# A change to a kernel

A Trainium2 kernel in Tile. Each change is traced through the code before it is run; then its result is given, and at the end why.

## The inputs

From the reference program:

~~~python
D_MODEL = 1024
BATCH = 1
SEQ = 128
DEPTH = 2
DEC_BATCH = 1
DEC_SEQ = 512
PAST_LEN = 256
GRID_W = 64
D_FF = 2816
N_MOD = 9
NORM_EPS = 1e-6
CHUNK = 128
D_SSM = 256
SSM_HEADS = 4
SSM_HEAD_DIM = 64
SSM_STATE = 128
SSM_GROUPS = 2
SSM_CONV = 3
SSM_CONV_CH = D_SSM + 2 * SSM_GROUPS * SSM_STATE
SSM_IN = D_SSM + SSM_CONV_CH + 2 * SSM_HEADS
D_HY = 256
HY_ORDER = 2
HY_CONV = 3
HY_BANDS = 16
HY_EMB = 1 + 2 * HY_BANDS
HY_HIDDEN = 64
HY_FAST_DECAY = 0.3
HY_SLOW_DECAY = 1.5
HY_TARGET = 1e-2
HY_IN = (HY_ORDER + 1) * D_HY
HY_FILT = 2 * HY_ORDER * D_HY
D_RET = 256
RET_HEADS = 4
RET_HEAD_DIM = 64
RET_IN = 4 * D_RET
ATT_HEADS = 4
ATT_KV_HEADS = 2
HEAD_DIM = 64
D_ATT = ATT_HEADS * HEAD_DIM
ATT_IN = D_ATT + 2 * ATT_KV_HEADS * HEAD_DIM
WINDOW = 128
ATT_BLOCK = 128
ROPE_BASE = 10000.0
D_MIX = D_SSM + D_HY + D_RET + D_ATT
D_IN = SSM_IN + HY_IN + RET_IN + ATT_IN
kernel_name = 'hybrid_ssd_hyena_retention_swa_prefix_trunk'
~~~

The reference program's inputs, by name, type and shape:

~~~text
x_prompt: float32 [1, 128, 1024]
x_sample: float32 [1, 512, 1024]
cache_k: float32 [1, 2, 256, 2, 64]
cache_v: float32 [1, 2, 256, 2, 64]
state_ssd: float32 [1, 2, 2, 4, 128, 64]
state_ret: float32 [1, 2, 2, 4, 64, 64]
c: float32 [1, 1024]
c_ctx: float32 [1024]
w_mod: float32 [2, 1024, 9216]
b_mod: float32 [2, 9216]
norm_w: float32 [2, 3, 1024]
ffn_w_in: float32 [2, 2, 1024, 5632]
ffn_w_out: float32 [2, 2, 2816, 1024]
mix_w_in: float32 [2, 1024, 3336]
mix_w_out: float32 [2, 1024, 1024]
ssd_conv_w: float32 [2, 3, 768]
ssd_conv_b: float32 [2, 768]
ssd_dt_bias: float32 [2, 2, 4]
ssd_a_log: float32 [2, 2, 4]
ssd_d: float32 [2, 4]
ssd_norm_w: float32 [2, 256]
hy_conv_w: float32 [2, 3, 768]
hy_conv_b: float32 [2, 768]
hy_w1: float32 [2, 33, 64]
hy_b1: float32 [2, 64]
hy_w2: float32 [2, 64, 64]
hy_b2: float32 [2, 64]
hy_w3: float32 [2, 64, 1024]
hy_freq: float32 [2, 64]
hy_bias: float32 [2, 2, 256]
ret_decay_logit: float32 [2, 2, 4]
ret_gn_w: float32 [2, 256]
attn_q_norm: float32 [2, 64]
attn_k_norm: float32 [2, 64]
attn_sink: float32 [2, 4]
~~~

## The kernel

This version passes the check below. Parts that the changes do not touch are left out, as marked.

~~~python
import math
from contextlib import ExitStack, contextmanager
import numpy as np
import concourse.bass as bass
import concourse.tile as tile
from concourse import mybir
from concourse.masks import make_identity
F32 = mybir.dt.float32
F32R = mybir.dt.float32r
AF = mybir.ActivationFunctionType
ALU = mybir.AluOpType
AX = mybir.AxisListType
PSUM = bass.MemoryType.PSUM
ADD, SUB, MUL, MAX, MIN, POW = ALU.add, ALU.subtract, ALU.mult, ALU.max, ALU.min, ALU.pow
NL = 2
EPS = 1e-6
NEG = -1.0e30
GCOLS = ((0, 128, 0), (128, 320, 1)), ((0, 320, 1),)
FFN_CHUNKS = (5, 5, 5, 4, 3), (4, 4, 4, 4, 3, 3)
KMAIN = 19
def coff(c):
    return 0 if c == 0 else 129 + 128 * (c - 1)
class PCols:
    def __init__(self):
        self.n = 0
        for name, w in (
            ("norm_w", 24), ("b_mod", 72), ("ssd_cw", 18), ("ssd_cb", 6), ("hy_cw", 18), ("hy_cb", 6),
            ("ssd_nw", 2), ("gn_w", 2), ("dt_bias", 1), ("hy_b1", 1), ("hy_b2", 1), ("hy_fr", 1),
            ("a_log", 8), ("d_skip", 4), ("sink", 4), ("dlog", 8), ("dlog2", 4),
        ):
            setattr(self, name, slice(self.n, self.n + w))
            self.n += w
PC = PCols()
_c1 = 6.28125
_c2 = math.floor((2.0 * math.pi - _c1) * 2.0**21) / 2.0**21
TWO_PI = (_c1, _c2, 2.0 * math.pi - _c1 - _c2)
class Trunk:
    def __init__(self, ctx, tc, I, O, tap=None):
        self.ctx, self.tc, self.nc, self.I, self.O = ctx, tc, tc.nc, I, O
        self.tap = tap or (lambda name, ap: None)
    def tt(self, out, a, b, op):
        self.nc.vector.tensor_tensor(out, a, b, op=op)
    def ts(self, out, a, s1, op0, s2=None, op1=None):
        if s2 is None:
            self.nc.vector.tensor_scalar(out, a, s1, None, op0=op0)
        else:
            self.nc.vector.tensor_scalar(out, a, s1, s2, op0=op0, op1=op1)
    def stt(self, out, a, s, b, op0, op1):
        self.nc.vector.scalar_tensor_tensor(out, a, s, b, op0=op0, op1=op1)
    def act(self, out, in_, f, **k):
        self.nc.scalar.activation(out, in_, f, **k)
    def acopy(self, out, in_):
        self.nc.scalar.copy(out, in_)
    def ccopy(self, out, in_):
        if CGACT:
            self.acopy(out, in_)
        else:
            self.nc.vector.tensor_copy(out, in_)
    def dma(self, out, in_):
        self.nc.sync.dma_start(out=out, in_=in_)
    def mm(self, out, lhsT, rhs, start=True, stop=True, **k):
        return self.nc.tensor.matmul(out, lhsT=lhsT, rhs=rhs, start=start, stop=stop, **k)
    def tr(self, out, in_):
        n = in_.shape[0]
        b = in_.base_partition()
        self.nc.tensor.transpose(out, in_, self.ident[b : b + n, b : b + n])
    def mx(self, *shape):
        t = self.mxp.tile([128, 512], F32, tag="mx", name="mx")
        return self.shaped(t, shape)
    @staticmethod
    def shaped(t, shape):
        n = int(np.prod(shape))
        t = t[:, :n]
        if len(shape) == 2:
            t = t.rearrange("p (a b) -> p a b", a=shape[0])
        elif len(shape) == 3:
            t = t.rearrange("p (a b c) -> p a b c", a=shape[0], b=shape[1])
        elif len(shape) == 4:
            t = t.rearrange("p (a b c d) -> p a b c d", a=shape[0], b=shape[1], c=shape[2])
        return t
    def small(self, shape, tag, bufs=2, dt=F32):
        return self.sp.tile(shape, dt, tag=tag, name=tag, bufs=bufs)
    def rsqrt(self, out, in_, scale):
        n = in_.shape[0]
        w = int(np.prod(in_.shape[1:]))
        v = self.small([128, 8], "rsq", bufs=4)
        self.ts(v[:n, :w], in_, scale, MUL, EPS, ADD)
        self.nc.gpsimd.tensor_tensor(out, v[:n, :w], self.mhalf[:n, :w], op=POW)
    def setup(self):
        tc, nc, ctx, I = self.tc, self.nc, self.ctx, self.I
        pool = lambda name, bufs=1, **k: ctx.enter_context(tc.tile_pool(name=name, bufs=bufs, **k))
# ... lines 92 to 99 left out
        self.ident = cp.tile([128, 128], F32, name="ident")
        make_identity(nc, self.ident)
        self.ones = cp.tile([128, 128], F32, name="ones")
        nc.gpsimd.memset(self.ones, 1.0)
        self.mhalf = cp.tile([128, 8], F32, name="mhalf")
        nc.gpsimd.memset(self.mhalf, -0.5)
        self.sel = cp.tile([128, 2], F32, name="sel")
        self.dma(self.sel, I["sel"])
        cond = cp.tile([128, 8, 2], F32, name="cond")
# ... lines 109 to 113 left out
        for li in range(NL):
            t = cp.tile([128, PC.n], F32, name=f"par{li}")
# ... lines 116 to 118 left out
        self.hw = [[cp.tile([128, 8, 322 if g == 0 else 320], F32R, name=f"h{p}{g}") for g in range(2)] for p in "hl"]
        self.hh, self.hl = ([[self.hw[p][g][:, m, 0:320] for g in range(2)] for m in range(8)] for p in range(2))
        self.mod = [cp.tile([128, 72, 2], F32, name=f"mod{li}") for li in range(NL)]
        self.sc = [cp.tile([128, 3, 8, 2], F32, name=f"sc{li}") for li in range(NL)]
        self.gate = [cp.tile([128, 3, 8, 2], F32, name=f"gate{li}") for li in range(NL)]
    def ring(self, name, n=640, dt=F32):
        return self.ringp.tile([128, n], dt, tag="ring", name=name)
    def xnew(self):
        t = [self.ring(f"x{m}") for m in range(8)]
        self.x = [[t[m][:, 320 * g : 320 * g + 320] for g in range(2)] for m in range(8)]
    def xload(self, src, behind=False):
        for g in range(2):
            for m in range(8):
                i = self.nc.sync.dma_start(out=self.x[m][g], in_=src[m, :, g * 320 : (g + 1) * 320])
                if behind:
                    self.tc.keep_in_program_order(i)
    def xspill(self, li, g):
        if g == 0:
            self.xd = self.drp.tile([8, 128, 640], F32, name=f"xd{li}")
        for m in range(8):
            self.dma(self.xd[m, :, g * 320 : (g + 1) * 320], self.x[m][g])
    def setup_mix(self, cp):
        I = self.I
        self.tri = cp.tile([128, 2, 128], F32, name="tri")
        self.dma(self.tri, I["tri"])
        self.amask = cp.tile([128, 640], F32, name="amask")
        self.dma(self.amask, I["amask"])
        self.rope = cp.tile([128, 2, 4, 64], F32, name="rope")
        self.dma(self.rope, I["rope"])
        self.lag = cp.tile([128, 2, 128], F32, name="lag")
        self.dma(self.lag, I["lag"])
        self.ramp = cp.tile([128, 4], F32, name="ramp")
        self.dma(self.ramp, I["ramp"])
    @contextmanager
    def tmp(self):
        with self.tc.tile_pool(name="tmp", bufs=2, side="right", reuse_waits="tile") as self.tp:
            yield
    def modulation_start(self, li, idx, pool, blocks=range(4)):
        pm = self.par[li]
        for cb in blocks:
            cb += 4 * idx
            ps = self.mx(256)
            for kh in range(2):
                raw = pool.tile([128, 1024], F32, tag="wms", name="wms", bufs=WMS)
# ... lines 163 to 166 left out
            row = pool.tile([128, 256], F32, tag="modrow", name="modrow", bufs=2)
# ... lines 168 to 174 left out
    def mod_finish(self, li, idx, first, count):
        pm = self.par[li]
        m = self.mod[li][:, 8 * idx + first : 8 * idx + first + count, :]
        n, what = divmod(idx, 3)
        if what == 1:
            nw = pm[:, PC.norm_w][:, 8 * n + first : 8 * n + first + count].unsqueeze(2).to_broadcast([128, count, 2])
            self.stt(self.sc[li][:, n, first : first + count], m, 1.0, nw, ADD, MUL)
        elif what == 2:
            self.ts(self.gate[li][:, n, first : first + count], m, 1.0 if n == 1 else 0.5, MUL)
    def condb_start(self, pool):
        cb = pool.tile([128, 2, 1024], F32, name="condb", bufs=1)
        for j in range(4):
            row = self.ring("condrow")[:1, :512]
            self.dma(row, self.I["condr"][j : j + 1])
            ps = self.mx(512)
            self.mm(ps, self.ones[0:1, :], row)
            self.act(cb[:, j // 2, 512 * (j % 2) : 512 * (j % 2) + 512], ps, AF.Silu)
        return cb
    def modulation(self, todo, pool, tiles=range(8), bufs=2, pin=False, cb=None):
        nc = self.nc
        if cb is None:
            cb = pool.tile([128, 2, 1024], F32, name="condb", bufs=1)
            self.dma(cb, self.I["condb"])
            self.act(cb, cb, AF.Silu)
        for li, idx in todo:
            for mt in tiles:
                mt += 8 * idx
                raw = pool.tile([128, 1024], F32, tag="wm", name="wm", bufs=bufs)
                self.dma(raw, self.I["wmodT"][li, mt])
                for st in range(2):
                    junk = pool.tile([128, 1024], mybir.dt.bfloat16, tag="wmj", name="wmj", bufs=1)
                    i = self.modpiece(junk, raw, cb[:, st], self.mod[li][:, mt, st : st + 1])
                    if pin:
                        self.tc.keep_in_program_order(i)
                        if st == 0:
                            yield
                self.tt(self.mod[li][:, mt], self.mod[li][:, mt],
                        self.par[li][:, PC.b_mod][:, mt : mt + 1].to_broadcast([128, 2]), ADD)
                if idx % 3 == 1:
                    self.mod_finish(li, idx, mt - 8 * idx, 1)
                elif mt == 8 * idx + 7:
                    self.mod_finish(li, idx, 0, 8)
                yield
    def modpiece(self, junk, raw, cb, out):
        return self.nc.vector.tensor_tensor_reduce(junk, raw, cb, 1.0, 0.0, op0=MUL, op1=ADD, accum_out=out)
    def square(self, m, g, adder=None):
        if m == 0 and g not in self.ssum:
            self.ssum[g] = self.tp.tile([128, 320], F32, tag="nsum", name="nsum", bufs=2), set()
        s, seen = self.ssum[g]
        if m in seen:
            return
        seen.add(m)
        if m == 0:
            self.act(s, self.x[m][g], AF.Square)
        else:
            sq = self.tp.tile([128, 320], F32, tag="nt", name="nsq", bufs=2)
            self.act(sq, self.x[m][g], AF.Square)
            (adder or (self.nc.vector if g and m > 5 else self.nc.gpsimd)).tensor_tensor(s, s, sq, op=ADD)
    def norm_stats(self, g, adder, pin):
# ... lines 234 to 243 left out
        dg = self.tp.tile([128, 320], F32, tag="nt", name="ndg", bufs=2)[:64].rearrange("p (a b) -> p a b", a=5)
# ... lines 245 to 248 left out
        return pb
    def shifts(self, li, n):
        sh = self.mod[li][:, 24 * n : 24 * n + 8, :]
        self.acopy(self.hw[0][0][:, :, 320:322], sh)
        self.tt(self.hw[1][0][:, :, 320:322], sh, self.hw[0][0][:, :, 320:322].bitcast(F32), SUB)
    def norm(self, li, n, g, adder=None, pin=False):
        pb = self.norm_stats(g, adder or self.nc.gpsimd, pin)
        yield
        for m in range(0, 8, 2):
            t = self.ring("nx").rearrange("p (a b) -> p a b", a=2)
            for i in range(2):
                for a, b, st in GCOLS[g]:
                    self.stt(t[:, i, a:b], self.x[m + i][g][:, a:b], self.sc[li][:, n, m + i, st : st + 1], pb[:, a:b], MUL, MUL)
            hi = self.hw[0][g][:, m : m + 2, 0:320]
            self.acopy(hi, t)
            self.tt(self.hw[1][g][:, m : m + 2, 0:320], t, hi.bitcast(F32), SUB)
    def norm7(self, li, n, g):
        pb = self.norm_stats(g, self.nc.gpsimd, False)
        yield
        self.V[g] = []
        for m in range(0, 8, 2):
            t = self.ring("nv").rearrange("p (a b) -> p a b", a=2)
            for i in range(2):
                for a, b, st in GCOLS[g]:
                    self.stt(t[:, i, a:b], self.x[m + i][g][:, a:b], self.sc[li][:, n, m + i, st : st + 1], pb[:, a:b], MUL, MUL)
                    self.act(t[:, i, a:b], t[:, i, a:b], AF.Identity, bias=self.mod[li][:, 24 * n + m + i, st : st + 1])
            self.split(self.hw[0][g][:, m : m + 2, 0:320], self.hw[1][g][:, m : m + 2, 0:320], t)
            self.V[g].append(t)
    def sums(self, j):
        b11, b21, b12, b22 = (self.V[g][j + 2 * i] for g in range(2) for i in range(2))
        T = lambda p, i: self.T[p][:, 2 * j : 2 * j + 2, i]
        self.tt(b11, b12, b11, SUB)
        self.tt(b12, b12, b22, SUB)
        self.split(T(0, 0), T(1, 0), b12)
        self.tt(b22, b22, b11, SUB)
        self.split(T(0, 1), T(1, 1), b22)
        self.tt(b21, b21, b22, SUB)
        self.split(T(0, 2), T(1, 2), b21)
    def split(self, hi, lo, t):
        self.acopy(hi, t)
        self.tt(lo, t, hi.bitcast(F32), SUB)
    def rawload(self, src, n):
        raw = self.wp.tile([128, 1024], F32, tag="raw", name="raw", bufs=RB)[:, :n]
        self.dma(raw, src)
        return raw
    def wload(self, src, n):
        return self.wsplit(self.rawload(src, n))
    def wsplit(self, t):
        n = int(np.prod(t.shape[1:]))
        hi = self.wp.tile([128, 1024], F32R, tag="hi", name="hi", bufs=WB)[:, :n]
        lo = self.wp.tile([128, 1024], F32R, tag="lo", name="lo", bufs=WB)[:, :n]
        self.acopy(hi, t)
        self.tt(lo, t, hi.bitcast(F32), SUB)
        return hi, lo
    def mm3(self, ps, parts):
        last = len(parts) - 1
        for k, (wh, wl, h, l) in enumerate(parts):
            self.mm(ps, wh, h, start=k == 0, stop=False)
            self.mm(ps, wh, l, start=False, stop=False)
            self.mm(ps, wl, h, start=False, stop=k == last)
    def unit(self, w, g, M=128, shifts=True):
        n = 322 if shifts and g == 0 else 320
        ps = self.mmp.tile([128, 512], F32, tag="mm", name="mm")[:M, :n]
        hi, lo = w
        self.mm3(ps, [(hi[:, k * M : (k + 1) * M], lo[:, k * M : (k + 1) * M],
                       self.hw[0][g][:, k, :n], self.hw[1][g][:, k, :n]) for k in range(8)])
        return ps
    def factor(self, which):
        if which in ("B11", "B21", "B22", "T1"):
            o, g = {"B11": (0, 0), "B21": (4, 0), "T1": (0, 1), "B22": (4, 1)}[which]
            return [(self.hh[j + o][g], self.hl[j + o][g]) for j in range(4)]
        return [[self.T[p][:, j, ("T3", "T2", "T4").index(which)] for p in range(2)] for j in range(4)]
    def product(self, ps, w, half, which, first, last):
        for j, (h, l) in enumerate(self.factor(which)):
            c = slice(512 * half + 128 * j, 512 * half + 128 * j + 128)
            k = {} if first else {"skip_group_check": True}
            self.mm(ps, w[0][:, c], h, start=first and j == 0, stop=False, **k)
            self.mm(ps, w[0][:, c], l, start=False, stop=False, **k)
            self.mm(ps, w[1][:, c], h, start=False, stop=j == 3, **k)
    def accumulate(self, li, n, m, g, ps):
        for a, b, st in GCOLS[g]:
            xs = self.x[m][g][:, a:b]
            self.stt(xs, ps[:, a:b], self.gate[li][:, n, m, st : st + 1], xs, MUL, ADD)
    def ffn(self, li, w, todo, rate, after_group, ahead=()):
        I, n = self.I, 2 * w
        ff = 0
        with self.tc.tile_pool(name="ffn", bufs=2, side="right", reuse_waits="tile") as mp, self.tmp(), \
                self.tc.tile_pool(name="mods", bufs=1, side="right", reuse_waits="tile") as modp:
            mods = self.modulation(todo, modp, bufs=MBUF, pin=PIN) if todo else iter(())
            credit = 0.0
            for ci, nk in enumerate(FFN_CHUNKS[0]):
                G = []
                for f in range(ff, ff + nk):
                    wg, wu = (ahead[i] if 2 * f + i < len(ahead) else self.wload(I["ffnin"][li, w, 2 * f + i], 1024)
                              for i in range(2))
                    gh = self.ring("gh", 640, F32R)
                    gl = self.ring("gl", 640, F32R)
                    for g in range(2):
                        c = slice(320 * g, 320 * g + 320)
                        pg = self.unit(wg, g)
                        if g == 0:
                            cg = mp.tile([128, 2, 2], F32, tag="cg", name="cg", bufs=3)
                            self.ccopy(cg[:, 0], pg[:, 320:322])
                        t = mp.tile([128, 320], F32, tag="sg", name="sg", bufs=3)
# ... lines 353 to 357 left out
                        p = mp.tile([128, 320], F32, tag="gu", name="gu")
# ... lines 359 to 361 left out
                        self.tt(gl[:, c], p, gh[:, c].bitcast(F32), SUB)
                        credit += 2.0 if ci == 0 else rate
                        while credit >= 1.0:
                            next(mods, None)
                            credit -= 1.0
                    G.append([(gh[:, 320 * g : 320 * g + 320], gl[:, 320 * g : 320 * g + 320]) for g in range(2)])
                if ci == len(FFN_CHUNKS[0]) - 1:
                    for _ in mods:
                        pass
                if ci < len(FFN_CHUNKS[0]) - 1:
                    for m in range(8):
                        hi, lo = self.wload(I["ffnoutA"][li, w, m, :, ff * 128 : (ff + nk) * 128], nk * 128)
                        for g in range(2):
                            ps = self.mmp.tile([128, 512], F32, tag="mm", name="mm")[:, :320]
                            self.mm3(ps, [(hi[:, k * 128 : (k + 1) * 128], lo[:, k * 128 : (k + 1) * 128]) + G[k][g]
                                          for k in range(nk)])
                            self.accumulate(li, n, m, g, ps)
                        next(mods, None)
                else:
                    ws = [self.wload(I["ffnoutB"][li, w, b], 1024) for b in range(3)]
                    for g in range(2):
                        for m in range(8):
                            if g and m == NPOS:
                                next(done, None)
                            ps = self.mmp.tile([128, 512], F32, tag="mm", name="mm")[:, :320]
                            parts = []
                            for k in range(nk):
                                b, j = divmod(m * nk + k, 8)
                                parts.append((ws[b][0][:, j * 128 : (j + 1) * 128],
                                              ws[b][1][:, j * 128 : (j + 1) * 128]) + G[k][g])
# ... lines 392 to 394 left out
                        if g:
                            next(done, None)
                        done = after_group(g)
                        next(done, None)
                    next(done, None)
                ff += nk
    def quad(self, li, w, f, sp, mp, halves):
        nc = self.nc
        gate, up = (self.rawload(self.I["ffnin"][li, w, 2 * f + i], 1024) for i in range(2))
        a11, a12, a21, a22 = gate[:, :512], gate[:, 512:], up[:, :512], up[:, 512:]
        sa = sp.tile([128, 2, 512], F32, tag="sa", name="sa", bufs=1)
        sb = sp.tile([128, 2, 512], F32, tag="sb", name="sb", bufs=SB)
        add = self.tt
        ab = self.wsplit(gate)
        add(sa[:, 0], a21, a11, SUB)
        add(sb[:, 0], a21, a22, ADD)
        add(sa[:, 1], sb[:, 0], a11, SUB)
        add(sb[:, 1], a12, sa[:, 1], SUB)
        new = lambda pool, tag, name: pool.tile([128, 512], F32, tag=tag, name=name)[:, :320]
        A, B, C = new(self.mmp, "mm", "mm"), new(self.mxp, "mx", "mb"), new(self.mxp, "mx", "mc")
        sg = mp.tile([128, 640], F32, tag="sg", name="sg", bufs=2)
        def copied(ps, name):
            t = mp.tile([128, 320], F32, tag="cp", name=name, bufs=CB)
            self.acopy(t, ps)
            return t
        self.product(B, ab, 1, "B21", True, True)
        self.product(A, ab, 0, "B11", True, False)
        p1 = copied(A, "p1")
        self.tt(sg[:, :320], B, p1, ADD)
        self.act(sg[:, :320], sg[:, :320], AF.Silu)
        wa = self.wsplit(sa.rearrange("p a b -> p (a b)"))
        self.product(C, wa, 0, "T3", True, False)
        p7 = copied(C, "p7")
        yield
        w4 = self.wsplit(a22)
        self.product(A, wa, 1, "T2", False, False)
        q = copied(A, "q")
        self.product(C, w4, 0, "T4", False, True)
        self.tt(q, C, q, ADD)
        self.tt(sg[:, :320], q, sg[:, :320], MUL)
        gh = self.ring("gh", 640, F32R)
        gl = self.ring("gl", 640, F32R)
        if halves:
            self.split(gh[:, :320], gl[:, :320], sg[:, :320])
        yield
        wb = self.wsplit(sb.rearrange("p a b -> p (a b)"))
        self.product(A, wb, 0, "T1", False, False)
        self.tt(p7, A, p7, ADD)
        yield
        self.product(A, wb, 1, "B22", False, True)
        self.act(sg[:, 320:], A, AF.Silu)
        self.tt(sg[:, 320:], p7, sg[:, 320:], MUL)
        o = 320 if halves else 0
        self.split(gh[:, o:], gl[:, o:], sg[:, o:])
        self.G.append([(gh[:, 320 * g : 320 * g + 320], gl[:, 320 * g : 320 * g + 320]) for g in range(2)])
    def ffn7(self, li, w, todo, rate, after_group):
        I, n = self.I, 2 * w
        pool = lambda name: self.tc.tile_pool(name=name, bufs=2, side="right", reuse_waits="tile")
        with pool("ws") as sp, pool("ffn") as mp, pool("mods") as modp, self.tmp():
            mods = self.modulation(todo, modp, bufs=MBUF, pin=PIN) if todo else iter(())
            credit = 0.0
            self.G = []
            def finish(q):
                for _ in q:
                    pass
            def down(ff, nk):
                G, self.G = self.G[:nk], self.G[nk:]
                for m in range(8):
                    hi, lo = self.wload(I["ffnoutA"][li, w, m, :, ff * 128 : (ff + nk) * 128], nk * 128)
                    for g in range(2):
                        ps = self.mmp.tile([128, 512], F32, tag="mm", name="mm")[:, :320]
                        self.mm3(ps, [(hi[:, k * 128 : (k + 1) * 128], lo[:, k * 128 : (k + 1) * 128]) + G[k][g]
                                      for k in range(nk)])
                        self.accumulate(li, n, m, g, ps)
                    next(mods, None)
            def direct(f):
                ws = [self.wload(I["ffnin"][li, w, 2 * f + i], 1024) for i in range(2)]
                sg = mp.tile([128, 640], F32, tag="sg", name="sg", bufs=2)
                gh = self.ring("gh", 640, F32R)
                gl = self.ring("gl", 640, F32R)
                for g in range(2):
                    c = slice(320 * g, 320 * g + 320)
                    self.act(sg[:, c], self.unit(ws[0], g, shifts=False), AF.Silu)
                    self.tt(sg[:, c], self.unit(ws[1], g, shifts=False), sg[:, c], MUL)
                    self.split(gh[:, c], gl[:, c], sg[:, c])
                self.G.append([(gh[:, 320 * g : 320 * g + 320], gl[:, 320 * g : 320 * g + 320]) for g in range(2)])
            for f in range(NDIR):
# ... lines 482 to 484 left out
            for j in range(2):
                self.split(self.hw[0][1][:, 2 * j : 2 * j + 2, 0:320], self.hw[1][1][:, 2 * j : 2 * j + 2, 0:320], self.V[0][j])
            ends = [sum(FFN_CHUNKS[1][: i + 1]) for i in range(len(FFN_CHUNKS[1]))]
            prev = None
            for f in range(NDIR, 22):
                q = self.quad(li, w, f, sp, mp, f == 21)
                next(q)
                if prev is not None:
                    next(prev)
                next(q)
                if prev is not None:
                    finish(prev)
                    if f in ends:
                        ci = ends.index(f)
                        down(f - FFN_CHUNKS[1][ci], FFN_CHUNKS[1][ci])
                prev = q
                credit += rate
                while credit >= 1.0:
                    next(mods, None)
                    credit -= 1.0
            finish(prev)
            for _ in mods:
                pass
            nk = FFN_CHUNKS[1][-1]
            ws = [self.wload(I["ffnoutB"][li, w, b], 1024) for b in range(3)]
            G = self.G
            for g in range(2):
                for m in range(8):
                    if g and m == NPOS:
                        next(done, None)
                    ps = self.mmp.tile([128, 512], F32, tag="mm", name="mm")[:, :320]
                    parts = []
                    for k in range(nk):
                        b, j = divmod(m * nk + k, 8)
                        parts.append((ws[b][0][:, j * 128 : (j + 1) * 128],
                                      ws[b][1][:, j * 128 : (j + 1) * 128]) + G[k][g])
                    self.mm3(ps, parts)
                    self.accumulate(li, n, m, g, ps)
                    if li + 1 < NL:
                        self.square(m, g)
                if g:
                    next(done, None)
                done = after_group(g)
                next(done, None)
            next(done, None)
    def sin(self, pool, a, ps, b, fr):
        n, L = a.shape
        k = pool.tile([64, 512], F32, tag="sk", name="sk")[:, :L]
        self.ts(a, ps, b, ADD, fr, MUL)
        magic = 12582912.0
        self.ts(k, a, 1.0 / (2.0 * math.pi), MUL, magic, ADD)
        self.ts(k, k, magic, SUB)
        for c in TWO_PI:
            self.stt(a, k, -c, a, MUL, ADD)
        self.ts(a, a, 3.1415925, MIN, -3.1415925, MAX)
        self.act(a, a, AF.Sin)
    def load_tables(self, pool, names=("fe", "fo", "ie")):
        I = self.I
        t = {}
        for n in names:
            t[n] = pool.tile([128, 2, 2, 256], F32, name=f"tab_{n}")
            self.dma(t[n], I["tab_" + n])
        n = 4 if "ie" in names else 2
        t["c"] = pool.tile([128, n, 128], F32, name="tab_c")
        self.dma(t["c"], I["tab_c"][:, :n])
        return t
    def filters(self, layers):
        nc, I = self.nc, self.I
        out = {}
        with self.tc.tile_pool(name="filt", bufs=1, reuse_waits="tile") as p:
            feats = p.tile([33, 640], F32, name="feats")
            self.dma(feats, I["feats"])
            W1, W2 = {}, {}
            for li in layers:
                W1[li] = p.tile([33, 64], F32, name="w1")
                self.dma(W1[li], I["hy_w1"][li])
                W2[li] = p.tile([64, 64], F32, name="w2")
                self.dma(W2[li], I["hy_w2"][li])
            tab = self.load_tables(p, ("fe", "fo"))
            win = p.tile([128, 5, 256], F32, name="win")
            self.dma(win, I["win"])
            for li in layers:
                pm = self.par[li]
                ks = self.drp.tile([2, 2, 128, 2, 2, 2, 128], F32, name=f"kern_s{li}")
                kc = self.drp.tile([2, 128, 2, 256], F32, name=f"kern_c{li}")
                out[li] = ks, kc
                b1, b2, fr = (pm[:64, s] for s in (PC.hy_b1, PC.hy_b2, PC.hy_fr))
                for L, f0 in ((512, 128), (128, 0)):
                    ps = self.mx(L)
                    self.mm(ps[:64], W1[li], feats[:, f0 : f0 + L])
                    h1 = p.tile([65, 512], F32, tag="h", name="h1", bufs=2)[:, :L]
# ... lines 576 to 578 left out
                    h2 = p.tile([65, 512], F32, tag="h", name="h2", bufs=2)[:, :L]
# ... lines 580 to 583 left out
                    for o in range(2):
                        w3 = p.tile([65, 512], F32, tag="w3", name="w3", bufs=1)
                        self.dma(w3, I["hy_w3"][li, o])
                        S = [p.tile([128, 4, 256], F32, tag=f"pm{j}", name=f"pm{j}")[:, :nt] for j in range(2)]
                        for t in range(nt):
# ... lines 589 to 595 left out
                            hw = p.tile([128, 2, 256], F32, tag="hw", name="hw", bufs=1)
# ... lines 597 to 602 left out
                        if L == 512:
                            for c in range(2):
                                for kt in range(2):
                                    kout = p.tile([128, 2, 256], F32, tag="kout", name="kout")
# ... lines 607 to 611 left out
                                    ev = p.tile([128, 256], F32, tag="kev", name="kev", bufs=1)
# ... lines 613 to 620 left out
                        else:
# ... lines 622 to 624 left out
                            kco = p.tile([128, 2, 256], F32, tag="kout", name="kco")
# ... lines 626 to 628 left out
    def evacuate(self, ps, g, out, cg, func=AF.Identity):
        if g == 0:
            self.ccopy(cg, ps[:, 320:322])
        for a, b, st in GCOLS[g]:
            self.act(out(320 * g + a, 320 * g + b), ps[:, a:b], func, bias=cg[:, st : st + 1])
    def mix_unit(self, li, i, func=AF.Identity):
        w = self.wload(self.I["mixin"][li, i], 1024)
        u = self.ring(f"u{i}", 644)
        cg = self.small([128, 2], "ucg", 4)
        for g in range(2):
            self.evacuate(self.unit(w, g), g, lambda a, b: u[:, a:b], cg, func)
        return u
    def conv_unit(self, li, i, cw, cb, ncw, silu):
        pm = self.par[li]
        w = self.wload(self.I["mixin"][li, i], 1024)
        pad = self.ring("pad", 644)
        for z in (0, 129, 642):
            self.nc.gpsimd.memset(pad[:, z : z + 1], 0.0)
        cg = self.small([128, 2], "ucg", 4)
        for g in range(2):
            self.evacuate(self.unit(w, g), g, lambda a, b: pad[:, a + 1 + (a >= 128) : b + 1 + (a >= 128)], cg)
        W = lambda k: pm[:, cw][:, 3 * ncw + k : 3 * ncw + k + 1]
        u = self.ring(f"u{i}", 644)
        o = u[:, 0:641]
        if ncw < CACT[silu]:
            self.act(o, pad[:, 1:642], AF.Identity, scale=W(1), bias=pm[:, cb][:, ncw : ncw + 1])
        else:
            self.ts(o, pad[:, 1:642], W(1), MUL, pm[:, cb][:, ncw : ncw + 1], ADD)
        self.stt(o, pad[:, 0:641], W(0), o, MUL, ADD)
        self.stt(o, pad[:, 2:643], W(2), o, MUL, ADD)
        if silu:
            self.act(o, o, AF.Silu)
        return u
    def hyena(self, li, U, ks, kc):
        nc = self.nc
        Y = U[2]
        with self.tc.tile_pool(name="hy", bufs=1, side=SIDES["hy"], reuse_waits="tile") as p:
            tab = self.load_tables(p)
            for o in range(2):
# ... lines 668 to 670 left out
                vt = p.tile([128, 256], F32, tag="cvt", name="cvt")
                self.acopy(vt, pt.rearrange("p a b -> p (a b)"))
                kk = p.tile([128, 2, 256], F32, tag="V0", name="ckk")
# ... lines 674 to 677 left out
                y = p.tile([128, 2, 256], F32, tag="A", name="cy")
                t = p.tile([128, 2, 256], F32, tag="B", name="ct")
# ... lines 680 to 691 left out
            for o in range(2):
                for h in range(2):
# ... lines 694 to 698 left out
                    vt = p.tile([128, 4, 128], F32, tag="vt", name="vt", bufs=2)
                    self.acopy(vt, pt)
                    K = p.tile([128, 2, 2, 2, 128], F32, tag="K", name="K", bufs=1)
                    self.dma(K, ks[o, h])
                    V = []
                    for c in range(2):
# ... lines 705 to 710 left out
                        ev = p.tile([128, 2, 128], F32, tag="ev", name="ev", bufs=2)
                        self.acopy(ev, pf[:, 0])
                        v = p.tile([128, 2, 2, 128], F32, tag=f"V{c}", name=f"V{c}", bufs=1)
# ... lines 714 to 719 left out
                    a = p.tile([128, 2, 2, 128], F32, tag="A", name="A", bufs=1)
                    b = p.tile([128, 2, 2, 128], F32, tag="B", name="B", bufs=1)
# ... lines 722 to 754 left out
    def ssd(self, li, UZ, UX, UB, UC, dtw):
        nc, I, O, pm = self.nc, self.I, self.O, self.par[li]
        Y = UZ
        with self.tc.tile_pool(name="ssd", bufs=1, side=SIDES["ssd"], reuse_waits="tile") as p:
            sm = lambda shape, name, bufs=1: p.tile(shape, F32, tag=name, name=name, bufs=bufs)
# ... lines 760 to 791 left out
            cd = self.drp.tile([5, 8 * 128], F32, name=f"cumd{li}")
# ... lines 793 to 798 left out
            INC = []
# ... lines 800 to 834 left out
            def out1(c):
# ... lines 836 to 839 left out
                EE = []
                for d in range(2):
                    E = sm([128, 4, 128], "E", 4)
# ... lines 843 to 853 left out
                M = EE[0]
# ... lines 855 to 889 left out
            def out2(c, y, rr):
                self.ts(y, y, rr, MUL)
                pt = self.mx(2, 128)
                for h in range(2):
                    self.tr(pt[:, h], y[:, 128 * h : 128 * h + 128])
                for h in range(2):
                    self.act(Y[h][:, 128 * c : 128 * c + 128], pt[:, h], AF.Copy, scale=pm[:, PC.ssd_nw][:, h : h + 1])
# ... lines 897 to 903 left out
    def retention(self, li, UQ, UK, UV, UG):
        nc, I, O, pm = self.nc, self.I, self.O, self.par[li]
        Y = UG
        with self.tc.tile_pool(name="ret", bufs=1, side=SIDES["ret"], reuse_waits="tile") as p:
            sm = lambda shape, name, bufs=1: p.tile(shape, F32, tag=name, name=name, bufs=bufs)
# ... lines 909 to 911 left out
            D = sm([128, 4, 128], "D")
# ... lines 913 to 929 left out
            KV, INC = [], []
# ... lines 931 to 960 left out
            def out1(c):
                o = 128 * c
                M = sm([128, 2, 2, 128], "M", 2)
# ... lines 964 to 1000 left out
            def out2(c, y, rr):
                o = 128 * c
                self.tt(y, y, rr.unsqueeze(2).to_broadcast([128, 4, 64]), MUL)
                pt = self.mx(2, 128)
                yf = y.rearrange("p h q -> p (h q)")
                for h in range(2):
                    self.tr(pt[:, h], yf[:, 128 * h : 128 * h + 128])
                for h in range(2):
                    self.stt(Y[h][:, o : o + 128], pt[:, h], pm[:, PC.gn_w][:, h : h + 1], UG[h][:, o : o + 128], MUL, MUL)
# ... lines 1010 to 1016 left out
    def attention(self, li, UQ, UK, UV):
        nc, I, O, pm = self.nc, self.I, self.O, self.par[li]
        Y = UQ
        with self.tc.tile_pool(name="att", bufs=1, side=SIDES["att"], reuse_waits="tile") as p:
            sm = lambda shape, name, bufs=1: p.tile(shape, F32, tag=name, name=name, bufs=bufs)
# ... lines 1022 to 1114 left out
            def values(c, sc, sums, blocks):
# ... lines 1116 to 1119 left out
                for h in range(4):
# ... lines 1121 to 1126 left out
                    if h % 2:
                        self.acopy(pT[:, 0:n1], p1)
                    else:
                        nc.vector.tensor_copy(pT[:, 0:n1], p1)
                    if nb > 4:
                        p2 = self.mx(128)
                        b = blocks[4][0]
                        self.tr(p2, sc[h][:, 128 * b : 128 * b + 128])
                        self.acopy(pT[:, 4], p2)
                    for i, (_, src) in enumerate(blocks):
                        v = UV[:, 128 * src : 128 * src + 128] if src >= 0 else cv[:, -1 - src]
                        self.mm(po[:, h], pT[:, i], v[:, 64 * kv : 64 * kv + 64], start=i == 0, stop=i == nb - 1)
# ... lines 1139 to 1159 left out
    def mix(self, li, kern, after_group):
        with self.tc.tile_pool(name="mixc", bufs=1, side="left", reuse_waits="tile") as p:
            self.setup_mix(p)
            Y = self.mixers(li, kern)
        with ExitStack() as ctx:
            self.fac = ctx
            ctx.enter_context(self.factors())
            self.mix_out(li, Y, after_group)
            self.fac = ctx.pop_all()
    def mixers(self, li, kern):
        I = self.I
        if FPOS[li] == 2:
            kern.update(self.filters([li]))
        hy = [[self.conv_unit(li, 2 * j + h, PC.hy_cw, PC.hy_cb, 2 * j + h, False) for h in range(2)] for j in range(3)]
        if FPOS[li] == 3:
            kern.update(self.filters([li]))
        YH = self.hyena(li, hy, *kern[li])
        Y = list(YH)
        for name in ORDER:
            if name == "ssd":
                UZ = [self.mix_unit(li, 6 + h, AF.Silu) for h in range(2)]
                sc = [self.conv_unit(li, 8 + j, PC.ssd_cw, PC.ssd_cb, j, True) for j in range(6)]
                w = self.wload(I["mixdt"][li], 64)
                dtw = []
                cg = self.small([128, 2], "ucg", 4)[:8]
                for g in range(2):
                    d = self.ring("dtw")[:8]
                    self.evacuate(self.unit(w, g, M=8), g, lambda a, b: d[:, a - 320 * g : b - 320 * g], cg)
                    dtw.append(d[:, :320])
                y = self.ssd(li, UZ, sc[0:2], sc[2:4], sc[4:6], dtw)
            elif name == "ret":
                ur = [self.mix_unit(li, 14 + j, AF.Silu if j >= 6 else AF.Identity) for j in range(8)]
                y = self.retention(li, ur[0:2], ur[2:4], ur[4:6], ur[6:8])
            else:
                ua = [self.mix_unit(li, 22 + j) for j in range(4)]
                y = self.attention(li, ua[0:2], ua[2], ua[3])
            for h in range(2):
                self.tap(f"y{name}_{li}_{h}", y[h][:, 0:640])
            Y += y
        return Y
    def mix_out(self, li, Y, after_group):
        I = self.I
        def split(k):
            off = 1 if k < 2 else 0
            for g in range(2):
                for a, b, st in GCOLS[g]:
                    o = 320 * g + a + (off if st else 0)
                    src = Y[k][:, o : o + b - a]
                    self.acopy(self.hh[k][g][:, a:b], src)
                    self.tt(self.hl[k][g][:, a:b], src, self.hh[k][g][:, a:b].bitcast(F32), SUB)
        self.xnew()
        self.xload(self.xd, XB)
        for part, ks in enumerate(MPARTS[:-1]):
            for k in ks:
                split(k)
            nk = len(ks)
            per = max(1, 8 // nk)
            for b in range(8 // per):
                hi, lo = self.wload(I[f"mixout{part}"][li, b], per * nk * 128)
                for m in range(per):
                    for g in range(2):
                        ps = self.mmp.tile([128, 512], F32, tag="mm", name="mm")[:, :320]
# ... lines 1222 to 1226 left out
        with self.tmp():
            ws = [self.wload(I[f"mixout{len(MPARTS) - 1}"][li, b], 1024) for b in range(2)]
            for g in range(2):
                for m in range(8):
                    if g and m == NPOS:
                        next(done, None)
                    ps = self.mmp.tile([128, 512], F32, tag="mm", name="mm")[:, :320]
                    parts = []
# ... lines 1235 to 1241 left out
                if g:
                    next(done, None)
                done = after_group(g)
                next(done, None)
            next(done, None)
    @contextmanager
    def factors(self):
        with self.tc.tile_pool(name="fac", bufs=1, side="left", reuse_waits="tile") as p:
            self.T = [p.tile([128, 4, 3, 320], F32R, name=f"t{q}") for q in "hl"]
            yield
    def store(self, g):
        for m in range(8):
            self.dma(self.O["yT"][m, :, g * 320 : (g + 1) * 320], self.x[m][g])
    def run(self):
        self.setup()
        with self.tc.tile_pool(name="start", bufs=2, side="right", reuse_waits="tile") as p, self.tmp():
            nc = self.nc
            cb = self.condb_start(p)
            self.xload(self.I["xT"])
            norms = [self.norm(0, 0, g, nc.vector, True) for g in range(2)]
            scale = self.modulation([(0, 1)], p, tiles=range(4, 8), bufs=SMB, cb=cb)
            shift = self.modulation([(0, 0)], p, tiles=range(2 * SPE, 8), bufs=SMB, cb=cb)
            for j in range(2 + SPE):
                self.modulation_start(0, 1 if j < 2 else 0, p, range(j % 2, j % 2 + 1) if j < 4 else range(j - 2, j - 1))
                for gen in (scale, scale) if j < 2 else (shift,):
                    next(gen, None)
                for g in range(2):
                    if j == SORD[g] or j == SORD[2 + g]:
                        next(norms[g], None)
            for _ in shift:
                pass
            self.shifts(0, 0)
            ahead = [self.wload(self.I["ffnin"][0, 0, i], 1024) for i in range(2)]
            for n in norms:
                next(n, None)
        kern = self.filters([0]) if FPOS[0] == 0 else {}
        todo = [[(0, i) for i in range(2, 9)] + [(1, 0)], [(1, 1)],
                [(1, i) for i in range(2, 9)], []]
        for li in range(NL):
            def n1(g):
                if g == 0:
                    self.shifts(li, 1)
                yield from self.norm(li, 1, g)
                self.xspill(li, g)
            def n2(g):
                yield from self.norm7(li, 2, g)
            def n3(g):
                if li + 1 < NL:
                    if g == 0:
                        self.shifts(li + 1, 0)
                    yield from self.norm(li + 1, 0, g)
                else:
                    self.store(g)
                    yield
            if li and FPOS[1] == 0:
                kern.update(self.filters([li]))
            self.ffn(li, 0, todo[2 * li], RATES[2 * li], n1, () if li else ahead)
            for m in range(8):
                for g in range(2):
                    self.tap(f"x1_{li}_{m}_{g}", self.x[m][g])
            self.mix(li, kern, n2)
            for m in range(8):
                for g in range(2):
                    self.tap(f"x2_{li}_{m}_{g}", self.x[m][g])
            self.ffn7(li, 1, todo[2 * li + 1], RATES[2 * li + 1], n3)
            self.fac.close()
ORDER = ("ssd", "att", "ret")
SIDES = {"hy": "left", "ssd": "right", "ret": "left", "att": "right"}
XB = False
MPARTS = (0, 1, 2, 3, 4, 5), (6, 7)
FPOS = (0, 0)
ALAG = 2
RLAG = 1
SLAG = 1
SB = 2
NDIR = 2
CB = 3
CGACT = True
MBUF = 2
NPOS = 8
RATES = 2.3, 1.0, 1.9, 1.0
PIN = True
WB = 3
EACT = 1
RB = 3
WMS = 6
SMB = 4
SPE = 4
CACT = 0, 0
SORD = 0, 0, 2, 9
SCB = 8
NB = 20
def prepare(inp):
# ... lines 1335 to 1363 left out
    w = a["mix_w_out"][:, rows, :].reshape(NL, 8, 128, 8, 128)
    for part, ks in enumerate(MPARTS):
        n = len(ks) * max(1, 8 // len(ks))
        v = w[:, list(ks)].transpose(0, 3, 1, 2, 4).reshape(NL, -1, n, 128, 128)
        r[f"mixout{part}"] = c(v.transpose(0, 1, 3, 2, 4).reshape(NL, -1, 128, n * 128))
# ... lines 1369 to 1452 left out
OUTS = {
# ... lines 1454 to 1456 left out
def build(tc, I, O, tap=None):
    with ExitStack() as ctx:
        Trunk(ctx, tc, I, O, tap).run()
def kernel(**inputs):
# ... lines 1461 to 1464 left out
    I = {k: nc.dram_tensor(f"in_{k}", v.shape, mybir.dt.from_np(v.dtype), kind="ExternalInput").ap()
         for k, v in arrays.items()}
    O = {k: nc.dram_tensor(f"out_{k}", s, F32, kind="ExternalOutput").ap() for k, s in OUTS.items()}
# ... lines 1468 to 1476 left out
~~~

## The check

Each version is built for the chip and then run in the instruction-level simulator with its race detector on. The run must end, and the outputs must be finite and agree with the reference within bounds. A version can fail by a data race, a semaphore race, a deadlock, NaN or inf, wrong values, a read of memory that it has not written, or a refusal by the build. The simulator fills memory that was never written with NaN and refuses most reads of bytes that still belong to an earlier tile. Tile gives a tile its slot at its first write; tiles of one tag take their slots in the order in which the code first writes them, while other ready work may be reordered; a deadlock over slots is found when the kernel is built.

## Change 1, to the kernel above

~~~diff
--- before.py
+++ after.py
@@ -16,7 +16,7 @@
 EPS = 1e-6
 NEG = -1.0e30
 GCOLS = ((0, 128, 0), (128, 320, 1)), ((0, 320, 1),)
-FFN_CHUNKS = (5, 5, 5, 4, 3), (4, 4, 4, 4, 3, 3)
+FFN_CHUNKS = 5, 5, 5, 4, 3
 KMAIN = 19
 def coff(c):
     return 0 if c == 0 else 129 + 128 * (c - 1)
@@ -336,7 +336,7 @@
                 self.tc.tile_pool(name="mods", bufs=1, side="right", reuse_waits="tile") as modp:
             mods = self.modulation(todo, modp, bufs=MBUF, pin=PIN) if todo else iter(())
             credit = 0.0
-            for ci, nk in enumerate(FFN_CHUNKS[0]):
+            for ci, nk in enumerate(FFN_CHUNKS):
                 G = []
                 for f in range(ff, ff + nk):
                     wg, wu = (ahead[i] if 2 * f + i < len(ahead) else self.wload(I["ffnin"][li, w, 2 * f + i], 1024)
@@ -365,10 +365,10 @@
                             next(mods, None)
                             credit -= 1.0
                     G.append([(gh[:, 320 * g : 320 * g + 320], gl[:, 320 * g : 320 * g + 320]) for g in range(2)])
-                if ci == len(FFN_CHUNKS[0]) - 1:
+                if ci == len(FFN_CHUNKS) - 1:
                     for _ in mods:
                         pass
-                if ci < len(FFN_CHUNKS[0]) - 1:
+                if ci < len(FFN_CHUNKS) - 1:
                     for m in range(8):
                         hi, lo = self.wload(I["ffnoutA"][li, w, m, :, ff * 128 : (ff + nk) * 128], nk * 128)
                         for g in range(2):
@@ -447,13 +447,18 @@
         o = 320 if halves else 0
         self.split(gh[:, o:], gl[:, o:], sg[:, o:])
         self.G.append([(gh[:, 320 * g : 320 * g + 320], gl[:, 320 * g : 320 * g + 320]) for g in range(2)])
-    def ffn7(self, li, w, todo, rate, after_group):
+    def ffn7(self, li, w, todo, ndir, rates, after_group):
         I, n = self.I, 2 * w
         pool = lambda name: self.tc.tile_pool(name=name, bufs=2, side="right", reuse_waits="tile")
         with pool("ws") as sp, pool("ffn") as mp, pool("mods") as modp, self.tmp():
             mods = self.modulation(todo, modp, bufs=MBUF, pin=PIN) if todo else iter(())
-            credit = 0.0
             self.G = []
+            credit = [0.0]
+            def some(rate):
+                credit[0] += rate
+                while credit[0] >= 1.0:
+                    next(mods, None)
+                    credit[0] -= 1.0
             def finish(q):
                 for _ in q:
                     pass
@@ -466,7 +471,7 @@
                         self.mm3(ps, [(hi[:, k * 128 : (k + 1) * 128], lo[:, k * 128 : (k + 1) * 128]) + G[k][g]
                                       for k in range(nk)])
                         self.accumulate(li, n, m, g, ps)
-                    next(mods, None)
+                    some(rates[1])
             def direct(f):
                 ws = [self.wload(I["ffnin"][li, w, 2 * f + i], 1024) for i in range(2)]
                 sg = mp.tile([128, 640], F32, tag="sg", name="sg", bufs=2)
@@ -477,16 +482,20 @@
                     self.act(sg[:, c], self.unit(ws[0], g, shifts=False), AF.Silu)
                     self.tt(sg[:, c], self.unit(ws[1], g, shifts=False), sg[:, c], MUL)
                     self.split(gh[:, c], gl[:, c], sg[:, c])
+                    some(rates[0])
                 self.G.append([(gh[:, 320 * g : 320 * g + 320], gl[:, 320 * g : 320 * g + 320]) for g in range(2)])
-            for f in range(NDIR):
+            ends = [sum(FFN_CHUNKS[: i + 1]) for i in range(len(FFN_CHUNKS))]
+            for f in range(ndir):
                 direct(f)
                 if f < 2:
                     self.sums(f)
+                if f + 1 in ends:
+                    nk = FFN_CHUNKS[ends.index(f + 1)]
+                    down(f + 1 - nk, nk)
             for j in range(2):
                 self.split(self.hw[0][1][:, 2 * j : 2 * j + 2, 0:320], self.hw[1][1][:, 2 * j : 2 * j + 2, 0:320], self.V[0][j])
-            ends = [sum(FFN_CHUNKS[1][: i + 1]) for i in range(len(FFN_CHUNKS[1]))]
             prev = None
-            for f in range(NDIR, 22):
+            for f in range(ndir, 22):
                 q = self.quad(li, w, f, sp, mp, f == 21)
                 next(q)
                 if prev is not None:
@@ -496,16 +505,13 @@
                     finish(prev)
                     if f in ends:
                         ci = ends.index(f)
-                        down(f - FFN_CHUNKS[1][ci], FFN_CHUNKS[1][ci])
+                        down(f - FFN_CHUNKS[ci], FFN_CHUNKS[ci])
                 prev = q
-                credit += rate
-                while credit >= 1.0:
-                    next(mods, None)
-                    credit -= 1.0
+                some(rates[2])
             finish(prev)
             for _ in mods:
                 pass
-            nk = FFN_CHUNKS[1][-1]
+            nk = FFN_CHUNKS[-1]
             ws = [self.wload(I["ffnoutB"][li, w, b], 1024) for b in range(3)]
             G = self.G
             for g in range(2):
@@ -520,7 +526,7 @@
                                       ws[b][1][:, j * 128 : (j + 1) * 128]) + G[k][g])
                     self.mm3(ps, parts)
                     self.accumulate(li, n, m, g, ps)
-                    if li + 1 < NL:
+                    if li + 1 < NL or w == 0:
                         self.square(m, g)
                 if g:
                     next(done, None)
@@ -1168,11 +1174,7 @@
             self.fac = ctx.pop_all()
     def mixers(self, li, kern):
         I = self.I
-        if FPOS[li] == 2:
-            kern.update(self.filters([li]))
         hy = [[self.conv_unit(li, 2 * j + h, PC.hy_cw, PC.hy_cb, 2 * j + h, False) for h in range(2)] for j in range(3)]
-        if FPOS[li] == 3:
-            kern.update(self.filters([li]))
         YH = self.hyena(li, hy, *kern[li])
         Y = list(YH)
         for name in ORDER:
@@ -1274,9 +1276,9 @@
             ahead = [self.wload(self.I["ffnin"][0, 0, i], 1024) for i in range(2)]
             for n in norms:
                 next(n, None)
-        kern = self.filters([0]) if FPOS[0] == 0 else {}
-        todo = [[(0, i) for i in range(2, 9)] + [(1, 0)], [(1, 1)],
-                [(1, i) for i in range(2, 9)], []]
+        kern = self.filters(range(NL))
+        todo = [[(0, i) for i in range(2, 9)], [(1, 0), (1, 1)],
+                [(1, i) for i in range(2, 8)], [(1, 8)]]
         for li in range(NL):
             def n1(g):
                 if g == 0:
@@ -1287,15 +1289,15 @@
                 yield from self.norm7(li, 2, g)
             def n3(g):
                 if li + 1 < NL:
-                    if g == 0:
-                        self.shifts(li + 1, 0)
-                    yield from self.norm(li + 1, 0, g)
+                    yield from self.norm7(li + 1, 0, g)
                 else:
                     self.store(g)
                     yield
-            if li and FPOS[1] == 0:
-                kern.update(self.filters([li]))
-            self.ffn(li, 0, todo[2 * li], RATES[2 * li], n1, () if li else ahead)
+            if li == 0:
+                self.ffn(li, 0, todo[0], RATES[0], n1, ahead)
+            else:
+                self.ffn7(li, 0, todo[2], NDIR[1], RATES[2], n1)
+                self.fac.close()
             for m in range(8):
                 for g in range(2):
                     self.tap(f"x1_{li}_{m}_{g}", self.x[m][g])
@@ -1303,23 +1305,22 @@
             for m in range(8):
                 for g in range(2):
                     self.tap(f"x2_{li}_{m}_{g}", self.x[m][g])
-            self.ffn7(li, 1, todo[2 * li + 1], RATES[2 * li + 1], n3)
-            self.fac.close()
+            self.ffn7(li, 1, todo[2 * li + 1], NDIR[2 * li], RATES[2 * li + 1], n3)
+        self.fac.close()
 ORDER = ("ssd", "att", "ret")
 SIDES = {"hy": "left", "ssd": "right", "ret": "left", "att": "right"}
 XB = False
 MPARTS = (0, 1, 2, 3, 4, 5), (6, 7)
-FPOS = (0, 0)
 ALAG = 2
 RLAG = 1
 SLAG = 1
 SB = 2
-NDIR = 2
+NDIR = 2, 12, 2
 CB = 3
 CGACT = True
 MBUF = 2
 NPOS = 8
-RATES = 2.3, 1.0, 1.9, 1.0
+RATES = 2.0, (1.5, 1.0, 0.5), (2.2, 1.0, 1.0), (1.7, 1.0, 0.0)
 PIN = True
 WB = 3
 EACT = 1
~~~

### Trace

1. The hunks, in order.
 - `FFN_CHUNKS` becomes one tuple, 5,5,5,4,3; `ffn` indexes it directly. This touches weight slices and the number of live `ring` tiles.
 - `ffn7` takes `ndir` and `rates`. `some(rate)` paces the modulation generator: `rates[0]` per group in `direct`, `rates[1]` per output tile in `down`, `rates[2]` per quad.
 - The direct loop can now call `down`.
 - `square` also runs when `w == 0`.
 - `mixers` loses the `FPOS` branches; `filters(range(NL))` runs once. This touches tags `w1`, `w2` and DRAM tiles `kern_s`, `kern_c`.
 - `todo` is redistributed. Index 8 of layer 1 moves into the last `ffn7`.
 - `n3` uses `norm7`; layer 1's first FFN becomes `ffn7`; `fac.close()` moves.
 - `NDIR` is 2,12,2; `RATES` holds triples; `FPOS` is gone.

2. Chunks. The prefix sums are 5,10,15,19,22, so the first four chunks cover 19, which equals `KMAIN`. The last chunk is 3, and `ffnoutB` loads 3 blocks of 8, which is 24 = 8 x 3. `wload(..., nk * 128)` is at most 640 of 1024 columns. The indices fit. Whether `prepare` names the constant is in lines left out.

3. Filters for two layers. `W1[li] = p.tile([33, 64], F32, name="w1")` asks twice for one tag in a pool with `bufs=1`. Does the second load block the first layer? The second load needs the slot of `W1[0]`, which is freed after the matmuls `self.mm(ps[:64], W1[li], ...)` of layer 0. Those matmuls need `feats` and an `mx` slot, not `W1[1]`. Tables and `win` are other tiles, and ready work may pass the waiting load. The printed lines show no cycle; the left-out lines of `filters` limit this. `kern_s{li}` and `kern_c{li}` have distinct names, and `kern[li]` exists before `mix` in both layers.

4. Factor pool. `mix(0)` leaves `self.fac` open through `pop_all`. `ffn7(0,1)` uses `self.T`, `ffn7(1,0)` rewrites and uses it, then `self.fac.close()` runs before `mix(1)` opens its `mixc` pool. `mix(1)` opens a new one, closed after the loop. `T` is alive at every `sums` and `product`.

5. Inputs of `ffn7(1,0)`. `n3` for layer 0 runs `norm7(1, 0, g)`, which fills `self.V[g]` and `hw`. It reads `sc[1][:, 0]` (index 1) and `mod[1]` rows 0 to 7 (index 0). Both are in `todo[1]`, and `for _ in mods: pass` drains that before the last group. `direct` calls `unit(..., shifts=False)`, which suits an input whose shift `norm7` has already added. `square` runs under `w == 0`, so `norm_stats` for `n1` gets its sums as before. These reads have writers.

6. Ring slots with `ndir` 12. The constant `NB = 20` may be the ring size (the pool line is left out). After `norm7`, 8 `x` and 8 `V` tiles live. `direct(0)` adds 2, making 18; `sums(0)` ends the use of three. `direct(1)` makes 17, and `sums(1)` leaves 14. Directs 2 to 4 bring 20, with `V[0][0]` and `V[0][1]` still waiting for the split. `down(0,5)` needs no ring tile and frees 10. Directs 5 to 9 repeat this. A fit of exactly 20 would not block.

7. How many generator calls finish one index? In `modulation` with `pin=PIN` true, `if st == 0: yield` and the closing `yield` give two calls per tile `mt`. Eight tiles take 16 calls. `elif mt == 8 * idx + 7: self.mod_finish(li, idx, 0, 8)` therefore runs in call 16. For gate indices this is the only printed writer: `self.ts(self.gate[li][:, n, first : first + count], ...)`.

8. Gate in `ffn(0,0)`: index 2 leads `todo[0]`. The first chunk has 5 x 2 groups at credit 2.0, or 20 calls, before the first `accumulate`. 20 covers 16.

9. Gate in `ffn7(0,1)`: `gate[0][:, 2]` comes from index 8 of layer 0, which ends `todo[0]` and is drained in `ffn(0,0)`. The 2-direct schedule there only paces indices 0 and 1 of layer 1, drained before `n3`.

10. Gate in `ffn7(1,0)`: `gate[1][:, 0]` comes from index 2, first in `todo[2]`. Directs 0 to 4 give ten steps of 2.2, about 22 calls, before `down(0, 5)`. 16 calls are reached. Indices 3 to 7 are drained before the last group, so `n1`, `mix_out` and `n2` of layer 1 find theirs.

11. Gate in `ffn7(1,1)`: the call is `ffn7(li, 1, todo[3], NDIR[2], RATES[3], n3)`, with `todo[3] = [(1, 8)]`, `ndir` 2 and rates (1.7, 1.0, 0.0). The two directs make four steps of 1.7. Credit goes 1.7, one call, 0.7; 2.4, two calls, 0.4; 2.1, two calls, 0.1; 1.8, one call, 0.8. That is 6 calls, so 3 of 8 tiles.
 The quads start at f = 2. Each ends in `some(rates[2])` with 0.0, so credit stays 0.8 and no call follows.
 At f = 5, `if f in ends` holds: `finish(prev)` and then `down(0, 5)` with `n = 2`.

12. Does anything advance the generator before that `down` reads? Its first trip runs `mm3`, then `self.accumulate(li, n, m, g, ps)` for both groups, and only then `some(rates[1])`. `accumulate` reads `self.gate[li][:, n, m, st : st + 1]`, here `gate[1][:, 2, 0, st]`, as the VectorE scalar of `stt`. Six calls have been made. The whole first `down` adds 8, making 14, after all 16 accumulates have been traced. Call 16 first falls in the second `down`, at f = 10.

13. Could other code have written `gate[1][:, 2]`? `modulation_start` has lines left out, but it is called in `run` only for layer 0, indices 0 and 1. Earlier `todo` lists end at index 7 of layer 1. The version before held index 8 in `todo[2]`, drained one FFN earlier; this change removed that. Part n = 2 of the tile has no writer before the read. Dependencies follow the code's order, so the later write is ordered after this read as a write after read, and cannot come first to supply it.

14. The remaining place: the end of `ffn7(1,1)` drains the generator, calls `store`, and then `self.fac.close()` runs. Nothing there repairs values already added into `x`.

15. Weighing. The finding of steps 11 to 13 is certain on any schedule: the first `down` of the last FFN reads 16 gate columns that no instruction has written. Step 3 is a smaller risk of a build-time slot cycle. The bytes of part n = 2 belong to the live `gate1` tile and still hold the simulator's NaN fill, so the same fault could also be noticed as NaN in `x`. The forecast is a failure by a read of never-written memory.

Verdict before the run: it reads memory that it has not written, or goes out of bounds (chance of passing: 4 in 100).

### Result

The version read memory that it had not written, or went out of bounds.

~~~text
RuntimeError: Attempt to read data for sbuf tensor gate1_112 (id: 31) accessed memory that's uninitialized
~~~

## Trying a fix

Steps 11 to 13 found this fault. The message's `gate1` is `self.gate[1]`. Its part n = 2, filled only by index 8's sixteenth generator call, is read by the first `accumulate` of `ffn7(1,1)` after six calls. The suffix 112 and id 31 are not derivable from printed lines.

~~~diff
--- before.py
+++ after.py
@@ -1321,5 +1321,5 @@
 MBUF = 2
 NPOS = 8
-RATES = 2.0, (1.5, 1.0, 0.5), (2.2, 1.0, 1.0), (1.7, 1.0, 0.0)
+RATES = 2.0, (1.5, 1.0, 0.5), (2.2, 1.0, 1.0), (4.0, 1.0, 0.0)
 PIN = True
 WB = 3
~~~

Two directs make four steps of exactly 4.0, hence 16 calls, and call 16 contains `mod_finish` before any `down`. Index 8 stays in the last FFN and the quads stay free of it. The margin is zero calls, but the count is exact. Denser pinned VectorE pieces still wait only for their loads and earlier pieces, and no pool grows. The failed read lay late in the run, so little remains hidden behind it. Chance of passing: 92 in 100.

The patched version passed the check.

The run confirms that 16 calls before the first `down` close the fault; it was not run on a chip. This cures: the write now precedes the read, and index 8 stays in the last FFN. It gives up the looser pacing in the directs. Draining `mods` before `down` is another place. "wait only for their loads and earlier pieces" is false: pieces also read `cb`, which `self.act(cb, cb, AF.Silu)` writes.

## Why change 1 failed

The deciding rule, that a write must precede its read in the code's order, follows from the code and the message. In the kernel before the change, index 8 stood in `todo[2]` and was drained by the preceding `ffn`, so every `down` of the last `ffn7` found its gate written. By the code, a chip would scale the FFN output by leftover SBUF bytes; not run.

The trace in hindsight. Steps 11 to 13 decided it, and their counts hold on a recount. Steps 3 and 6 stay partly open in the trace: the first rests on left-out lines of `filters`, the second on a guess that `NB` is the ring size. A deadlock over slots is found when the kernel is built, and change 1 was built and reached the simulated read, so its own run already rules out such a deadlock in both places. The patched version keeps the same `filters(range(NL))` and `ndir` 12, and its run ended with the right outputs. Step 15's remark that NaN might show instead is answered by the message, which reports the read itself.

To carry over. When a value's producer is a generator paced by credits and moved into the stage that uses it, count the calls the producer needs and the calls made before the first read in code order; a drain at the end of the stage does not help an earlier read.
